# One transformer layer: retention, RWKV and attention mixers, then gated feed-forward

A Trainium2 kernel in Tile, and a series of changes to it. Each change is traced through the code, then its result is given.

The kernel runs one layer over 256 tokens and 2048 features, with features on partitions. Weights and modulation blocks arrive through one list, `stream_items`, and are consumed in that order; weight tiles and activations are each split into a high and a low float32r part, so each product takes three matmuls into PSUM. A single loop over 400 chunks of eight weight tiles issues the `in`, `out`, `up` and `down` projections (chunks 0 to 103, 104 to 135, 136 to 311 and 312 to 399), while generator tasks for the mixers advance between chunks and `hooks` run at set chunks. Tiles come from tagged pools, and a tile takes a slot of its tag at its first write, once an earlier holder's accesses are over. `finish` turns the mean square of the last residual into a reciprocal root, broadcasts it over partitions and stores the scaled output.

## The inputs

The reference program's inputs, by name, type and shape:

~~~text
x: float32 [1, 256, 2048]
c: float32 [1, 2048]
w_in: float32 [1, 2048, 6592]
w_out: float32 [1, 2048, 2048]
rwkv_mu: float32 [1, 1984]
rwkv_w0: float32 [1, 512]
rwkv_w_up: float32 [1, 96, 512]
rwkv_a0: float32 [1, 512]
rwkv_a_up: float32 [1, 96, 512]
rwkv_g_up: float32 [1, 256, 512]
rwkv_k_k: float32 [1, 512]
rwkv_k_a: float32 [1, 512]
rwkv_r_k: float32 [1, 8, 64]
rwkv_ln_w: float32 [1, 512]
rwkv_ln_b: float32 [1, 512]
w_ffn_up: float32 [1, 2048, 11264]
ffn_conv_w: float32 [1, 3, 11264]
ffn_conv_b: float32 [1, 11264]
w_ffn_down: float32 [1, 5632, 2048]
w_ada: float32 [1, 2048, 12288]
b_ada: float32 [1, 12288]
norm_mix: float32 [1, 2048]
norm_ffn: float32 [1, 2048]
norm_final: float32 [2048]
~~~

## The kernel

This version passes the check below. Parts that the changes do not touch are left out, as marked.

~~~python
import math
import numpy as np
import concourse.bass as bass
import concourse.tile as tile
from concourse import mybir
F32 = mybir.dt.float32
F32R = mybir.dt.float32r
I32 = mybir.dt.int32
AF = mybir.ActivationFunctionType
OP = mybir.AluOpType
AX = mybir.AxisListType
T = 256
D = 2048
NF = 16
DFF = 5632
NP = DFF // 128
EPS = 1e-6
GN_EPS = 64e-5
S_TILES = [12, 13, 14, 15, 4, 5, 6, 7]
W_TILES = [0, 1, 2, 3, 8, 9, 10, 11]
R_TILES = list(range(16, 28))
M_TILES = list(range(28, 52))
VISITS = (28, 12, 14)
UP_BEGUN = (22, 8, 4)
def spread(*lists):
    keyed = [((i + 0.5) / len(a), n, x) for n, a in enumerate(lists) for i, x in enumerate(a)]
    return [x for _, _, x in sorted(keyed, key=lambda v: v[:2])]
def weight_order():
    order = {}
    def build(m, visits, nk):
        left = {}
        out = []
        for t, ks in visits:
            n = left.get(t, nk)
            left[t] = n - len(ks)
            part = (3 if left[t] == 0 else 0) if n == nk else (2 if left[t] == 0 else 1)
            out += [(t, k, k == ks[0], k == ks[-1], part) for k in ks]
        assert not any(left.values())
        order[m] = out
    out, done = [], {}
    def visit(t, upto):
        a = done.get(t, 0)
        done[t] = upto
        if upto > a:
            part = 3 if upto - a == NF else 0 if a == 0 else 2 if upto == NF else 1
            out.extend((t, k, k == a, k == upto - 1, part) for k in range(a, upto))
    for f in range(4):
        out += [(t, f, f == 0, False, 3) for t in S_TILES] + [(t, f, f == 0, f == 3, 0) for t in W_TILES]
    for t in W_TILES:
        done[t] = 4
    others = R_TILES + M_TILES
    n1, m2, m3 = VISITS
    phases = [[(t, 4) for t in spread(others[:12], others[12:n1])],
              spread([(t, 8) for t in others[n1:]], [(t, 8) for t in others[:m2]]),
              [(t, 12) for t in W_TILES + others[:m3]]]
    for g, visits in enumerate(phases):
        for i in range(4):
            f = 4 * g + 4 + i
            n = len(visits)
            for t, k in visits[n * i // 4:n * (i + 1) // 4]:
                visit(t, k)
            out += [(t, f, False, f == NF - 1, 3) for t in S_TILES]
    for t in W_TILES + others:
        visit(t, NF)
    order["in"] = out
    K = lambda a, b: list(range(4 * a, 4 * b))
    early, rest = K(0, 1) + K(2, 3), K(3, 4)
    build("out", [(t, early) for t in range(8)] + [(t, early + rest) for t in range(8, NF)]
          + [(t, rest + K(1, 2)) for t in range(8)] + [(t, K(1, 2)) for t in range(8, NF)], NF)
    pairs = []
    n = 0
    for b in UP_BEGUN:
        pairs.append(list(range(n, n + b)))
        n += b
    v = [(t, K(0, g + 1)) for g in range(3) for i in pairs[g] for t in (i, NP + i)]
    whole = list(range(n, NP))
    last = spread(*pairs) + whole
    for i in last:
        g = next((g for g in range(3) if i in pairs[g]), -1)
        v += [(t, K(g + 1, 4)) for t in (i, NP + i)]
    build("up", v, NF)
    build("down", [(t, last) for t in range(NF)], NP)
    return order, {i: n for n, i in enumerate(last)}
ORDER, RANK = weight_order()
VEC = {}
# ... lines 86 to 91 left out
NVEC = _n
CST = {}
_n = 0
for _name, _w in (("ident", 128), ("mean", 1), ("one", 1), ("sel", 2), ("d16", 2), ("par", 2), ("blk", 128),
                  ("mask", 256), ("ndist", 256)):
    CST[_name] = (_n, _w)
    _n += _w
NCST = _n
def constants():
# ... lines 101 to 103 left out
    def put(name, a):
        o, w = CST[name]
        c[:, o:o + w] = a
    put("ident", p == i)
    put("blk", p // 64 == i // 64)
    same = p // 32 == i // 32
    put("mask", np.concatenate([same & (p < i), same & (p <= i)], 1))
    own = np.where(p >= i, -(p - i), -1e30)
    put("ndist", np.concatenate([-(128 + p - i), own], 1))
    put("mean", 1.0 / D)
    put("one", 1.0)
    put("sel", p // 64 == np.arange(2)[None, :])
    put("d16", (p % 32) // 16 == np.arange(2)[None, :])
    put("par", p % 2 == np.arange(2)[None, :])
    dec = np.zeros((128, 4, 256))
    j = np.arange(128)[:, None]
    t = np.arange(256)[None, :]
    for h in range(4):
        lg = math.log1p(-(2.0 ** (-5 - h)))
        dec[:, h] = np.where(t >= j, np.exp(lg * np.maximum(t - j, 0)), 0.0) * 64 ** -0.5
    return c.astype(np.float32), dec.reshape(128, -1).astype(np.float32)
ADA = {"mix_shift": 0, "mix_gain": 16, "g1": 32, "ffn_shift": 48, "ffn_gain": 64, "g2": 80}
RAWB, EXTRA, CONVB, AHEAD = 3, 2, 3, 2
LATE_ADA = (16, 4, 4, 2, 0, 7, 9, 6)
EARLY = 6
WAITS = (8, 20, 24)
TASKS = 5
LEAD = ((112, 0), (145, 8), (152, 6), (164, 4), (172, 3), (186, 1))
def trunk(tc, A):
    nc = tc.nc
    V, S, PE, G = nc.vector, nc.scalar, nc.tensor, nc.gpsimd
    from contextlib import ExitStack
    ctx = ExitStack()
    def pool(name, bufs, **kw):
        return ctx.enter_context(tc.tile_pool(name=name, bufs=bufs, **kw))
    const = pool("const", 1)
    arena = pool("arena", 30)
    stream = pool("stream", 1)
    small = pool("small", 1)
    region = ctx.enter_context(ExitStack())
    extra = region.enter_context(tc.tile_pool(name="extra", bufs=EXTRA))
    mixer, tail = [], []
    def new_stage(pools, name, **kw):
        region.close()
        pools.append(region.enter_context(tc.tile_pool(name=name, reuse_waits="tile", **kw)))
    psum = pool("psum", 1, space=bass.MemoryType.PSUM)
    count = [0]
    def nm(s):
        count[0] += 1
        return f"{s}{count[0]}"
    def s4(name, dt=F32):
        return arena.tile([128, 4, T], dt, tag="s4", name=nm(name))
    def s2(name, dt=F32):
        return mixer[0].tile([128, 512], dt, tag="s2", name=nm(name), bufs=5)
    def s1(name, dt=F32):
        return mixer[0].tile([128, T], dt, tag="s1", name=nm(name), bufs=7)
    def tiny(name, w, dt=F32, bufs=4):
        return small.tile([128, w], dt, tag=f"t{w}", name=nm(name), bufs=bufs)
    alive = [0]
    def done(n=1):
        alive[0] -= n
    def bank(name="bg"):
        alive[0] += 1
        return psum.tile([128, 512], F32, tag="bg", name=nm(name), bufs=4)
    def flat(ap):
        return ap.rearrange("p a b -> p (a b)")
    def rsqrt(x, w):
        y = tiny("rsy", w)
        a = tiny("rsa", w)
        yi = y.bitcast(I32)
        V.tensor_scalar(yi, x.bitcast(I32), 1, None, op0=OP.logical_shift_right)
        V.tensor_scalar(yi, yi, -1.0, float(0x5F3759DF), op0=OP.mult, op1=OP.add)
        for _ in range(3):
            V.scalar_tensor_tensor(a, y, -0.5, y, op0=OP.mult, op1=OP.mult)
            V.tensor_tensor(a, a, x, op=OP.mult)
            V.scalar_tensor_tensor(y, a, 1.5, y, op0=OP.add, op1=OP.mult)
        return y
    cst = const.tile([128, NCST], F32, name="cst")
    vec = const.tile([128, NVEC], F32, name="vec")
# ... lines 183 to 185 left out
    def K(name, a=0, b=None):
        o, w = CST[name]
        return cst[:, o + a:o + (w if b is None else b)]
    def vv(name, i=0, n=1):
        o, _ = VEC[name]
        return vec[:, o + i:o + i + n]
    ident = K("ident")
    XT = [s4("x") for _ in range(4)]
    for g in range(4):
        nc.sync.dma_start(XT[g], A["xT"][:, 4 * g:4 * g + 4, :])
    def mix(a, b):
        out = []
        n = max(len(a), 1)
        j = 0
        for i, x in enumerate(a):
            out.append(x)
            want = (i + 1) * len(b) // n
            out += b[j:want]
            j = want
        return out + b[j:]
    def ada(kind, fs):
        return [("ada", p, f) for f in fs for p in ((kind,) if kind[0] == "g" else (kind + "_shift", kind + "_gain"))]
    blk = {m: [("w", m, b) for b in range(len(ORDER[m]) // 16)] for m in ORDER}
    win, out, up, down = (blk[m] for m in ("in", "out", "up", "down"))
    def begun(m, f):
        return next(n for n, o in enumerate(ORDER[m]) if o[1] >= f) // 16
    stream_items = []
    for f in range(4):
        stream_items += ada("mix", [f]) + win[f:f + 1]
    cut = [begun("in", f) for f in range(4, NF)]
    for f in range(4, NF):
        part = win[4 if f == 4 else cut[f - 5]:cut[f - 4]]
        stream_items += mix(part[:-1], ada("mix", [f])) + part[-1:]
    n_extra = len(stream_items)
    n_lead = len(stream_items) + len(win) - cut[-1] + 16
    late = ada("g1", range(NF)) + ada("ffn", range(NF))
    cut_up = [begun("up", 4 * g) for g in range(4)]
    parts = [(win[cut[-1]:], 0)] + [(out[n:n + 5], 0) for n in range(0, 20, 5)]
    parts += [(up[cut_up[g]:cut_up[g + 1]], 2) for g in range(3)]
    for n, (part, after) in zip(LATE_ADA, parts):
        n_part = len(part) - after
        stream_items += mix(part[:n_part], late[:n]) + part[n_part:]
        late = late[n:]
    cut = cut_up
    stream_items += mix(up[cut[3]:-2], ada("g2", range(4))) + up[-2:]
    stream_items += mix(down[:30], ada("g2", range(4, NF))) + down[30:]
    raws = []
    kinds = []
    chunks = []
    loaded = [0]
    consumed = [0]
    def lead():
        c = len(chunks)
        return next((n for end, n in LEAD if c < end), 0)
    def place(it):
        n = loaded[0]
        held = [kinds[i] for i in range(consumed[0], n)]
        if it[0] == "w" and n >= n_lead and held.count("arena") < lead():
            return "arena", [flat(s4("raw")) for _ in range(2)]
        if held.count("raw") + held.count("extra") < RAWB + EXTRA * (n < n_extra):
            if n < n_extra and n % 5 in (1, 3):
                return "extra", [extra.tile([128, 2048], F32, tag="raw", name=nm("raw"))]
            return "raw", [stream.tile([128, 2048], F32, tag="raw", name=nm("raw"), bufs=RAWB)]
        return None
    def pump():
        while loaded[0] < len(stream_items):
            it = stream_items[loaded[0]]
            got = place(it)
            if got is None:
                return
            kinds.append(got[0])
            raws.append(got[1])
            src = A["w_" + it[1]][it[2]] if it[0] == "w" else A["w_ada"][ADA[it[1]] + it[2]]
            w = 2048 // len(got[1])
            for i, r in enumerate(got[1]):
                nc.sync.dma_start(r, src[:, w * i:w * i + w])
            loaded[0] += 1
            if loaded[0] == 9:
                nc.sync.dma_start(cst[:, csplit:], A["cst"][:, csplit:])
                nc.sync.dma_start(vec[:, vsplit:], A["vec"][:, vsplit:])
    pump()
    silu_c = const.tile([128, 16], F32, name="silu_c")
    S.activation(silu_c, vv("c", 0, 16), AF.Silu)
    cb = const.tile([128, D], F32, name="cb")
    def ybank(name):
        return psum.tile([128, 512], F32, tag="y", name=nm(name), bufs=1)
    def mean_square(x):
        acc = None
        for g in range(4):
            sq = s4("sq")
            S.activation(sq, x[g], AF.Square)
            if acc is None:
                acc = sq
            else:
                V.tensor_tensor(acc, acc, sq, op=OP.add)
        V.tensor_tensor(acc[:, 0:2], acc[:, 0:2], acc[:, 2:4], op=OP.add)
        V.tensor_tensor(acc[:, 0], acc[:, 0], acc[:, 1], op=OP.add)
        ms = ybank("ms")
        for h in range(2):
            PE.matmul(ms[:, h:h + 1], acc[:, 0, 128 * h:128 * h + 128], K("mean"), start=(h == 0), stop=True,
                      skip_group_check=True)
        return ms
    def norm_bcast(ms, name):
        m = tiny("m", 2)
        V.tensor_scalar(m, ms[:, 0:2], EPS, None, op0=OP.add)
        r = rsqrt(m, 2)
        out = ybank(name)
        for h in range(2):
            PE.matmul(out[:, 128 * h:128 * h + 128], r[:, h:h + 1].to_broadcast([128, 128]), ident,
                      start=True, stop=True)
        return out
    XN = {"mix": XT}
    RS = {}
    def norm_scale(ms, kind):
        ps = norm_bcast(ms, "rs")
        RS[kind] = small.tile([128, T], F32, tag="rs", name="rs_" + kind)
        S.copy(RS[kind], ps[:, 0:T])
    ms = mean_square(XT)
    for g in range(4):
        ps = psum.tile([128, 512], F32, tag="bg", name=nm("cb"), bufs=4)
        for j in range(4):
            PE.matmul(ps[:, 128 * j:128 * j + 128], silu_c[:, 4 * g + j:4 * g + j + 1].to_broadcast([128, 128]), ident,
                      start=True, stop=True)
        S.copy(cb[:, 512 * g:512 * g + 512], ps)
    norm_scale(ms, "mix")
    mod = {n: const.tile([128, NF], F32, name=f"mod_{n}") for n in ADA}
    bias1 = const.tile([128, 96], F32, name="bias1")
    V.tensor_scalar(bias1, vv("b_ada", 0, 96), 1.0, None, op0=OP.add)
    H = {}
    known = {}
    def ada_block(p, f, raw):
        m = mod[p][:, f:f + 1]
        V.scalar_tensor_tensor(raw, raw, 1.0, cb, op0=OP.mult, op1=OP.mult, accum_out=m)
        if p[-4:] == "gain":
            V.scalar_tensor_tensor(m, m, bias1[:, ADA[p] + f:ADA[p] + f + 1], vv("norm_" + p[:3], f), op0=OP.add,
                                   op1=OP.mult)
            known[p[:3]] = f + 1
            if p[:3] in XN:
                h_tile(p[:3], f)
        else:
            V.tensor_tensor(m, m, vv("b_ada", ADA[p] + f), op=OP.add)
    def split(g, sl, src):
        if g not in MX:
            MX[g] = s4("mxhi", F32R), s4("mxlo", F32R)
        hi, lo = (flat(x)[:, sl] if isinstance(sl, slice) else x[:, :, sl[0]] for x in MX[g])
        S.copy(hi, src)
        V.tensor_tensor(lo, src, hi.bitcast(F32), op=OP.subtract)
    def h_tile(kind, f):
        g, j = f // 4, f % 4
        if g not in H:
            H[g] = s4("hhi", F32R), s4("hlo", F32R)
        hi, lo = H[g]
        gain, shift = (mod[kind + n][:, f:f + 1] for n in ("_gain", "_shift"))
        xn = small.tile([128, T], F32, tag="xn", name=nm("xn"), bufs=2)
        V.scalar_tensor_tensor(xn, XN[kind][g][:, j], gain, RS[kind], op0=OP.mult, op1=OP.mult)
        S.activation(hi[:, j], xn, AF.Identity, bias=shift)
        V.scalar_tensor_tensor(lo[:, j], xn, shift, hi[:, j].bitcast(F32), op0=OP.add, op1=OP.subtract)
# ... lines 343 to 345 left out
    def convert_until(c):
        while len(chunks) <= c and pos[0] < len(stream_items):
# ... lines 348 to 351 left out
            else:
                half = half_of[0]
                hi = stream.tile([128, 8, 128], F32R, tag="hi", name=nm("hi"), bufs=CONVB)
                lo = stream.tile([128, 8, 128], F32R, tag="lo", name=nm("lo"), bufs=CONVB)
# ... lines 356 to 369 left out
    def group_tile(t):
        g = t // 4
        if g not in proj:
            proj[g] = s4(f"proj{g}_")
        return proj[g][:, t % 4]
    moba_tiles = {}
    def evac_in(t, part, ps):
        if t < 28:
            dst = group_tile(t)
# ... lines 379 to 396 left out
    MX = {}
    finished = set()
    def retention():
# ... lines 400 to 405 left out
        ss = const.tile([128, 8], F32, name="ret_ss")
        O = s4("ret_o")
# ... lines 408 to 502 left out
    def rwkv():
        omu = const.tile([128, 16], F32, name="omu")
        V.tensor_scalar(omu, vv("mu", 0, 16), -1.0, 1.0, op0=OP.mult, op1=OP.add)
        oka = const.tile([128, 4], F32, name="oka")
        V.tensor_scalar(oka, vv("k_a", 0, 4), -1.0, 1.0, op0=OP.mult, op1=OP.add)
        wua = arena.tile([128, 2, 512], F32, tag="s4", name="wua")
        S.copy(wua[:, 0, 0:1], proj[3][:, 3, 0:1])
        G.dma_start(wua, A["wua"])
        gup = arena.tile([128, 2, 512], F32, tag="s4", name="gup")
        S.copy(gup[:, 0, 0:1], proj[3][:, 3, 0:1])
        G.dma_start(gup, A["g_up"])
        def shift(grp):
            x = proj[grp]
            m = s4("rwm")
            for j in range(4):
                t = 4 * grp + j
                S.activation(m[:, j], x[:, j], AF.Copy, scale=omu[:, t:t + 1])
                V.scalar_tensor_tensor(m[:, j, 1:], x[:, j, 0:T - 1], vv("mu", t), m[:, j, 1:],
                                       op0=OP.mult, op1=OP.add)
            return m
# ... lines 523 to 584 left out
        PC = const.tile([128, 4, 8], F32, name="pc")
        R = [arena.tile([128, 8, 128], F32, tag="s4", name=f"R{h}") for h in range(2)]
        vT, bT, kT = (arena.tile([128, 2, 512], F32, tag="s4", name=n) for n in ("vT", "bT", "kT"))
# ... lines 588 to 645 left out
        X = {}
        YV = arena.tile([128, 2, 512], F32, tag="s4", name="yv")
# ... lines 648 to 722 left out
        bd = [arena.tile([128, 8, 128], F32, tag="s4", name=f"bd{h}") for h in range(2)]
# ... lines 724 to 770 left out
        U = arena.tile([128, 2, 512], F32, tag="s4", name="U")
        sb = mixer[0].tile([128, 4, 128], F32, name="sb")
        pcs = mixer[0].tile([128, 4, 128], F32, name="pcs")
        V.memset(sb, 0.0)
        mixed = s4("mix_rwkv")
        for h in range(2):
            y = psum.tile([128, 512], F32, tag="y", name=f"yps{h}", bufs=1)
            for hd in range(8):
                cs = slice(64 * hd, 64 * hd + 64)
                PE.matmul(y[:, cs], ident, YV[:, h, cs], start=(hd == 0), stop=False, skip_group_check=True)
            yield 2
            for q in range(4):
# ... lines 783 to 787 left out
                if c > 0:
                    ups = bank("u")
                    for f in range(4):
                        PE.matmul(ups[pb, 128 * f:128 * f + 128], M1[:, f, ts], sb[:, f], start=True, stop=True)
                    for f in range(4):
                        PE.matmul(y[pb, 128 * f:128 * f + 128], Rt[:, f, ts], sb[:, f], start=False, stop=False,
                                  skip_group_check=True)
                if c < 7:
                    sp = bank("sp")
                    for f in range(4):
                        fs = slice(128 * f, 128 * f + 128)
                        PE.matmul(sp[:, fs], kT[pb, h, fs], vT[pb, h, fs], start=(f == 0), stop=False,
                                  skip_group_check=True)
                if c > 0:
                    V.tensor_tensor(uu, ups[pb].rearrange("p (a b) -> p a b", a=8), u0, op=OP.add)
                    done()
                    if c < 7:
                        for f in range(4):
                            S.activation(pcs[:, f], sb[:, f], AF.Copy, scale=PC[:, f, c:c + 1])
                else:
                    V.tensor_copy(uu, u0)
                yield
                if c < 7:
                    for f in range(4):
                        fs = slice(128 * f, 128 * f + 128)
                        PE.matmul(sp[:, fs], bT[pb, h, fs], U[pb, h, fs], start=False, stop=True,
                                  skip_group_check=True)
                    spv = sp.rearrange("p (a b) -> p a b", a=4)
                    for e in range(2):
                        eb = slice(64 * e, 64 * e + 64)
                        es = slice(64 * e, 64 * e + 64)
                        if c > 0:
                            V.tensor_tensor(sb[eb, :, es], spv[eb, :, es], pcs[eb, :, es], op=OP.add)
                        else:
                            V.tensor_copy(sb[eb, :, es], spv[eb, :, es])
                    done()
                yield 2 * (q < 3)
            for hd in range(8):
                PE.matmul(y[:, 64 * hd:64 * hd + 64], X[h, hd // 4][:, hd % 4, 128:256],
                          U[:, h, 64 * hd:64 * hd + 64], start=False, stop=True, skip_group_check=True)
            yield
            y8 = y.rearrange("p (a b) -> p a b", a=8)
            mean = tiny("mean", 8)
            V.tensor_reduce(mean, y8, axis=AX.X, op=OP.add)
            V.tensor_scalar(mean, mean, -1.0 / 64, None, op0=OP.mult)
            yc = s2("yc")
            yc8 = yc.rearrange("p (a b) -> p a b", a=8)
            V.tensor_tensor(yc8, y8, mean[:, :, None].to_broadcast([128, 8, 64]), op=OP.add)
            sq = s2("sq")
            S.activation(sq, yc, AF.Square, scale=0.125)
            yield
            var = tiny("var", 8)
            V.tensor_reduce(var, sq.rearrange("p (a b) -> p a b", a=8), axis=AX.X, op=OP.add)
            V.tensor_scalar(var, var, GN_EPS, None, op0=OP.add)
            rstd = rsqrt(var, 8)
            V.tensor_tensor(yc8, yc8, rstd[:, :, None].to_broadcast([128, 8, 64]), op=OP.mult)
            yield 1
            yt = bank("yt")
            for f in range(4):
                PE.transpose(yt[:, 128 * f:128 * f + 128], yc[:, 128 * f:128 * f + 128], ident)
            yield
            sl = slice(128 * h, 128 * h + 128)
            for f in range(4):
                dst = mixed[:, f, sl]
                V.scalar_tensor_tensor(dst, yt[:, 128 * f:128 * f + 128], vv("ln_w", f), bv[:, f, sl],
                                       op0=OP.mult, op1=OP.add)
                V.scalar_tensor_tensor(dst, dst, vv("ln_b", f), gate[:, f, sl], op0=OP.add, op1=OP.mult)
            done()
            split(1, (sl,), mixed[:, :, sl])
            yield
        finished.add(1)
    x1 = []
    def step(t):
        try:
            need = next(t)
            return (t, need or 0)
        except StopIteration:
            return None
    def run_tasks(n):
        for i in range(n):
            head = first_task[0]
            if head and alive[0] + head[1] <= 3 and (i % 2 == 0 and not hold - finished or not tasks):
                first_task[0] = step(head[0])
                continue
            for i, (t, need) in enumerate(tasks):
                if alive[0] + need <= 3:
                    break
            else:
                if head and alive[0] + head[1] <= 3:
                    first_task[0] = step(head[0])
                continue
            tasks.pop(i)
            again = step(t)
            if again:
                tasks.append(again)
    def run_until(ready):
        while not ready():
            run_tasks(1)
    def out_start():
        for g in range(4):
            x = s4("x1")
            S.copy(x[:, 0, 0:1], mod["g1"][:, NF - 1:])
            G.dma_start(x, A["xT"][:, 4 * g:4 * g + 4, :])
            x1.append(x)
        for g in (0, 2):
            run_until(lambda: g in finished)
    def wait_for(g):
        run_until(lambda: g in finished)
    def evac_out(t, part, ps):
        dst = x1[t // 4][:, t % 4]
        V.scalar_tensor_tensor(dst, ps, mod["g1"][:, t:t + 1], dst, op0=OP.mult, op1=OP.add)
        if part == 2:
            if t:
                norm_sum()
            norm_acc(t, dst)
    norm = {}
    def norm_acc(t, x):
        sq = small.tile([128, T], F32, tag="xn", name=nm("nsq"), bufs=2)
        S.activation(sq, x, AF.Square)
        norm.setdefault("sq", []).append(sq)
    def norm_sum(last=False):
        while len(norm["sq"]) > (not last):
            t = norm["n"] = norm.get("n", -1) + 1
            if t == 0:
                norm["ps"] = psum.tile([128, 512], F32, tag="y", name=nm("nps"), bufs=1)
            sq = norm["sq"].pop(0)
            for h in range(2):
                PE.matmul(norm["ps"][:, h:h + 1], sq[:, 128 * h:128 * h + 128], K("mean"), start=(t + h == 0),
                          stop=(t == NF - 1), skip_group_check=True)
    XG = []
    c0 = const.tile([128, 2 * EARLY], F32, name="c0")
    def ffn_early():
        new_stage(tail, "tail", bufs=4)
        hi, lo = (tail[0].tile([128, 4, T + 2], F32R, tag="gt", name=n) for n in ("xghi", "xglo"))
        XG.extend((hi, lo))
        gain, shift = mod["ffn_gain"], mod["ffn_shift"]
        for f in range(4):
            S.activation(hi[:, f, 0:T], x1[0][:, f], AF.Copy, scale=gain[:, f:f + 1])
            V.scalar_tensor_tensor(lo[:, f, 0:T], x1[0][:, f], gain[:, f:f + 1], hi[:, f, 0:T].bitcast(F32),
                                   op0=OP.mult, op1=OP.subtract)
        sh = shift[:, 0:4, None].to_broadcast([128, 4, 2])
        S.copy(hi[:, :, T:], sh)
        V.tensor_tensor(lo[:, :, T:], sh, hi[:, :, T:].bitcast(F32), op=OP.subtract)
    def ffn_start():
        norm_sum(True)
        norm_scale(norm["ps"], "ffn")
        XN["ffn"] = x1
        H.clear()
        for f in range(known["ffn"]):
            hooks.setdefault(first_up + H_LAG + f // 2, []).append(lambda f=f: h_tile("ffn", f))
    def scale_early():
        for i in range(EARLY // 2):
            V.tensor_tensor(UP[i], UP[i], RS["ffn"][:, None, :].to_broadcast([128, 4, T]), op=OP.mult)
    GT = {}
    uv = {}
    UP = {}
    def evac_up(t, part, ps):
        i = t % NP
        if part == 0:
            if i // 2 not in UP:
                UP[i // 2] = s4("up")
            S.copy(UP[i // 2][:, 2 * (i % 2) + t // NP], ps[:, 0:T])
            if i < EARLY:
                S.copy(c0[:, 2 * i + t // NP:2 * i + t // NP + 1], ps[:, T:T + 1])
                if i == EARLY - 1 and t >= NP:
                    scale_early()
            return
        if part < 3:
            sb = UP[i // 2][:, 2 * (i % 2) + t // NP]
            if i < EARLY:
                j = 2 * i + t // NP
                V.scalar_tensor_tensor(sb, ps, c0[:, j:j + 1], sb, op0=OP.add, op1=OP.add)
            else:
                V.tensor_tensor(sb, ps, sb, op=OP.add)
            ps = sb
        u = tail[0].tile([128, T], F32, tag="u", name=nm("u"), bufs=5)
        S.activation(u, ps, AF.Identity, scale=vv("cw2", t), bias=vv("cb", t))
        V.scalar_tensor_tensor(u[:, 1:], ps[:, 0:T - 1], vv("cw1", t), u[:, 1:], op0=OP.mult, op1=OP.add)
        V.scalar_tensor_tensor(u[:, 2:], ps[:, 0:T - 2], vv("cw0", t), u[:, 2:], op0=OP.mult, op1=OP.add)
        if t < NP:
            uv[t] = u
            return
        S.activation(u, u, AF.Silu)
        v = uv.pop(i)
        V.tensor_tensor(v, v, u, op=OP.mult)
        g, j = RANK[i] // 4, RANK[i] % 4
        if g not in GT:
            first = lambda n: tail[0].tile([128, 4, T], F32R, tag="gt", name=nm(n))
            GT[g] = (first("ghi"), first("glo")) if g < 2 else (s4("ghi", F32R), s4("glo", F32R))
        hi, lo = GT[g]
        S.copy(hi[:, j], v)
        V.tensor_tensor(lo[:, j], v, hi[:, j].bitcast(F32), op=OP.subtract)
    def evac_down(t, part, ps):
        dst = x1[t // 4][:, t % 4]
        V.scalar_tensor_tensor(dst, ps, mod["g2"][:, t:t + 1], dst, op0=OP.mult, op1=OP.add)
        if t == 0:
            norm["acc"] = small.tile([128, T], F32, tag="rs", name="final_sq")
            S.activation(norm["acc"], dst, AF.Square)
        else:
            sq = small.tile([128, T], F32, tag="xn", name=nm("nsq"), bufs=2)
            S.activation(sq, dst, AF.Square)
            V.tensor_tensor(norm["acc"], norm["acc"], sq, op=OP.add)
        S.activation(dst, dst, AF.Copy, scale=vv("norm_final", t))
    def finish():
        ps = bank("ms")
        for h in range(2):
            PE.matmul(ps[:, h:h + 1], norm["acc"][:, 128 * h:128 * h + 128], K("mean"), start=(h == 0), stop=True,
                      skip_group_check=True)
        rs = norm_bcast(ps, "rs3")
        for g in range(4):
            V.tensor_tensor(x1[g], x1[g], rs[:, None, 0:T].to_broadcast([128, 4, T]), op=OP.mult)
            nc.sync.dma_start(A["outT"][:, 4 * g:4 * g + 4, :], x1[g])
    def operands(m, k):
        src = H if m in ("in", "up") else MX if m == "out" else GT
        if m == "down":
            k = RANK[k]
        hi, lo = src[k // 4]
        return hi[:, k % 4], lo[:, k % 4]
    evac = {"in": evac_in, "out": evac_out, "up": evac_up, "down": evac_down}
    n_chunks = sum(len(w) for w in ORDER.values()) // 8
    H_LAG = 2
    first_mix = next(n for n, o in enumerate(ORDER["in"]) if o[4] == 2) // 8 + 1
    first_out = len(ORDER["in"]) // 8
    first_up = first_out + len(ORDER["out"]) // 8
    first_down = first_up + len(ORDER["up"]) // 8
    hooks.setdefault(first_mix, []).append(lambda: new_stage(mixer, "mixer", bufs=1))
    hooks.setdefault(first_out, []).append(out_start)
    hooks.setdefault(first_out + WAITS[0], []).append(lambda: wait_for(3))
    hooks.setdefault(first_out + WAITS[1], []).append(lambda: wait_for(1))
    hooks.setdefault(first_out + WAITS[2], []).append(ffn_early)
    hooks.setdefault(first_up, []).append(ffn_start)
    opened, both, pair, turn = {}, {}, [None], [0]
    for c in range(n_chunks):
        convert_until(c + AHEAD)
        for f in hooks.pop(c, []):
            f()
        m, base, whi, wlo = chunks[c]
        ready = []
        for j in range(8):
            t, k, first, last, part = ORDER[m][base + j]
            if first:
                spare = c >= first_up
                turn[0] += 1
                if m == "in" and k == 0 and t in S_TILES + W_TILES:
                    if t % 2 == 0:
                        tag, n = ("bg", 4) if t in S_TILES else ("mm", 3) if t != W_TILES[-2] else ("y", 1)
                        pair[0] = psum.tile([128, 512], F32, tag=tag, name=nm("pair"), bufs=n)
                    both[t] = pair[0]
                    opened[t] = pair[0][:, T * (t % 2):T * (t % 2) + T]
                elif spare and turn[0] % 2:
                    opened[t] = psum.tile([128, 512], F32, tag="bg", name=nm("mm"), bufs=4)
                else:
                    opened[t] = psum.tile([128, 512], F32, tag="mm", name=nm("mm"), bufs=3)
            early = m == "up" and t % NP < EARLY and k < 4
            ps = opened[t][:, 0:T + 2] if early else opened[t][:, 0:T]
            hi, lo = (x[:, k] for x in XG) if early else operands(m, k)
            two = t in both
            PE.matmul(ps, whi[:, j], hi, start=first and not (two and t % 2), stop=False, skip_group_check=two)
            PE.matmul(ps, whi[:, j], lo, start=False, stop=False, skip_group_check=two)
            PE.matmul(ps, wlo[:, j], hi, start=False, stop=last, skip_group_check=two)
            if last:
                del opened[t]
                if not two:
                    ready.append((t, part, ps))
                elif t % 2:
                    ready.append((t - 1, part, both.pop(t)))
                    del both[t - 1]
        for t, part, ps in ready:
            evac[m](t, part, ps)
        run_tasks(TASKS)
    finish()
    ctx.close()
_INS = ["vec", "cst", "dec", "xT", "w_ada", "w_in", "w_out", "w_up", "w_down", "wua", "g_up"]
def layouts(inputs):
    f = {k: np.asarray(v) for k, v in inputs.items()}
    fm = lambda a: np.ascontiguousarray(a.reshape(-1, 128).T)
    a = {}
    a["xT"] = np.ascontiguousarray(f["x"][0].T.reshape(NF, 128, T).transpose(1, 0, 2))
    mu = np.zeros((16, 128), np.float32)
    m0 = f["rwkv_mu"][0]
# ... lines 1068 to 1089 left out
    def cut(w, order, kt):
        n = w.shape[1] // 128
        t = w.reshape(kt, 128, n, 128)
        ks = np.array([o[1] for o in order])
        ts = np.array([o[0] for o in order])
        blocks = t[ks, :, ts, :].reshape(-1, 16, 128, 128)
        return np.ascontiguousarray(blocks.transpose(0, 2, 1, 3)).reshape(-1, 128, 2048)
# ... lines 1097 to 1104 left out
    p[:, 3584:] = q
    a["w_in"] = cut(p, ORDER["in"], NF)
    a["w_out"] = cut(f["w_out"][0], ORDER["out"], NF)
    a["w_up"] = cut(f["w_ffn_up"][0], ORDER["up"], NF)
    a["w_down"] = cut(f["w_ffn_down"][0], ORDER["down"], NP)
    return a
def kernel(**inputs):
    import concourse.bacc as bacc
    from concourse.bass_utils import run_bass_kernel_spmd
    nc = bacc.Bacc("TRN2", target_bir_lowering=False, num_devices=1)
    arrays = layouts(inputs)
    A = {n: nc.dram_tensor(n, arrays[n].shape, F32, kind="ExternalInput").ap() for n in _INS}
    A["outT"] = nc.dram_tensor("outT", (128, NF, T), F32, kind="ExternalOutput").ap()
    with tile.TileContext(nc) as tc:
        trunk(tc, A)
    r = run_bass_kernel_spmd(nc, [arrays], core_ids=[0])
    o = np.asarray(r.results[0]["outT"])
    return np.ascontiguousarray(o.transpose(2, 1, 0)).reshape(1, T, D)
~~~

## The check

Each version is built for the chip and then run in the instruction-level simulator with its race detector on. The run must end, and the outputs must be finite and agree with the reference within bounds. A version can fail by a data race (a PSUM bank conflict among them), a semaphore race, a deadlock, NaN or inf, wrong values, a read of memory that it has not written, or a refusal by the build. The simulator fills memory that was never written with NaN and refuses most reads of bytes that still belong to an earlier tile. Tile gives a tile its slot at its first write; tiles of one tag take their slots in the order in which the code first writes them, while other ready work may be reordered; a deadlock over slots is found when the kernel is built.

## Change 1, to the kernel above

~~~diff
--- before.py
+++ after.py
@@ -20,7 +20,7 @@
 W_TILES = [0, 1, 2, 3, 8, 9, 10, 11]
 R_TILES = list(range(16, 28))
 M_TILES = list(range(28, 52))
-VISITS = (28, 12, 14)
+VISITS = (30, 20, 17)
 UP_BEGUN = (22, 8, 4)
 def spread(*lists):
     keyed = [((i + 0.5) / len(a), n, x) for n, a in enumerate(lists) for i, x in enumerate(a)]
@@ -124,11 +124,11 @@
     return c.astype(np.float32), dec.reshape(128, -1).astype(np.float32)
 ADA = {"mix_shift": 0, "mix_gain": 16, "g1": 32, "ffn_shift": 48, "ffn_gain": 64, "g2": 80}
 RAWB, EXTRA, CONVB, AHEAD = 3, 2, 3, 2
-LATE_ADA = (16, 4, 4, 2, 0, 7, 9, 6)
-EARLY = 6
-WAITS = (8, 20, 24)
+LATE_ADA = (18, 2, 4, 2, 0, 7, 7, 8)
+EARLY = 8
+WAITS = (7, 20, 28)
 TASKS = 5
-LEAD = ((112, 0), (145, 8), (152, 6), (164, 4), (172, 3), (186, 1))
+LEAD = ((116, 0), (145, 8), (152, 6), (164, 4), (172, 3), (186, 1))
 def trunk(tc, A):
     nc = tc.nc
     V, S, PE, G = nc.vector, nc.scalar, nc.tensor, nc.gpsimd
@@ -215,7 +215,7 @@
     cut = [begun("in", f) for f in range(4, NF)]
     for f in range(4, NF):
         part = win[4 if f == 4 else cut[f - 5]:cut[f - 4]]
-        stream_items += mix(part[:-1], ada("mix", [f])) + part[-1:]
+        stream_items += part + ada("mix", [f]) if f == 4 else mix(part[:-1], ada("mix", [f])) + part[-1:]
     n_extra = len(stream_items)
     n_lead = len(stream_items) + len(win) - cut[-1] + 16
     late = ada("g1", range(NF)) + ada("ffn", range(NF))
@@ -897,23 +897,21 @@
         dst = x1[t // 4][:, t % 4]
         V.scalar_tensor_tensor(dst, ps, mod["g1"][:, t:t + 1], dst, op0=OP.mult, op1=OP.add)
         if part == 2:
-            if t:
-                norm_sum()
             norm_acc(t, dst)
     norm = {}
     def norm_acc(t, x):
-        sq = small.tile([128, T], F32, tag="xn", name=nm("nsq"), bufs=2)
-        S.activation(sq, x, AF.Square)
-        norm.setdefault("sq", []).append(sq)
-    def norm_sum(last=False):
-        while len(norm["sq"]) > (not last):
-            t = norm["n"] = norm.get("n", -1) + 1
-            if t == 0:
-                norm["ps"] = psum.tile([128, 512], F32, tag="y", name=nm("nps"), bufs=1)
-            sq = norm["sq"].pop(0)
-            for h in range(2):
-                PE.matmul(norm["ps"][:, h:h + 1], sq[:, 128 * h:128 * h + 128], K("mean"), start=(t + h == 0),
-                          stop=(t == NF - 1), skip_group_check=True)
+        if t == 0:
+            norm["acc"] = small.tile([128, T], F32, tag="rs", name=nm("acc"))
+            S.activation(norm["acc"], x, AF.Square)
+        else:
+            sq = small.tile([128, T], F32, tag="xn", name=nm("nsq"), bufs=2)
+            S.activation(sq, x, AF.Square)
+            G.tensor_tensor(norm["acc"], norm["acc"], sq, op=OP.add)
+    def norm_mean(ps):
+        for h in range(2):
+            PE.matmul(ps[:, h:h + 1], norm["acc"][:, 128 * h:128 * h + 128], K("mean"), start=(h == 0), stop=True,
+                      skip_group_check=True)
+        return ps
     XG = []
     c0 = const.tile([128, 2 * EARLY], F32, name="c0")
     def ffn_early():
@@ -929,8 +927,7 @@
         S.copy(hi[:, :, T:], sh)
         V.tensor_tensor(lo[:, :, T:], sh, hi[:, :, T:].bitcast(F32), op=OP.subtract)
     def ffn_start():
-        norm_sum(True)
-        norm_scale(norm["ps"], "ffn")
+        norm_scale(norm_mean(ybank("nps")), "ffn")
         XN["ffn"] = x1
         H.clear()
         for f in range(known["ffn"]):
@@ -980,23 +977,15 @@
     def evac_down(t, part, ps):
         dst = x1[t // 4][:, t % 4]
         V.scalar_tensor_tensor(dst, ps, mod["g2"][:, t:t + 1], dst, op0=OP.mult, op1=OP.add)
-        if t == 0:
-            norm["acc"] = small.tile([128, T], F32, tag="rs", name="final_sq")
-            S.activation(norm["acc"], dst, AF.Square)
-        else:
-            sq = small.tile([128, T], F32, tag="xn", name=nm("nsq"), bufs=2)
-            S.activation(sq, dst, AF.Square)
-            V.tensor_tensor(norm["acc"], norm["acc"], sq, op=OP.add)
+        norm_acc(t, dst)
         S.activation(dst, dst, AF.Copy, scale=vv("norm_final", t))
     def finish():
-        ps = bank("ms")
-        for h in range(2):
-            PE.matmul(ps[:, h:h + 1], norm["acc"][:, 128 * h:128 * h + 128], K("mean"), start=(h == 0), stop=True,
-                      skip_group_check=True)
+        rs = norm_bcast(norm_mean(bank("ms")), "rs3")
         rs = norm_bcast(ps, "rs3")
-        for g in range(4):
-            V.tensor_tensor(x1[g], x1[g], rs[:, None, 0:T].to_broadcast([128, 4, T]), op=OP.mult)
-            nc.sync.dma_start(A["outT"][:, 4 * g:4 * g + 4, :], x1[g])
+        for a, b in ((0, 1), (1, 4), (4, 8), (8, 12), (12, 16)):
+            x = x1[a // 4][:, a % 4:(b - 1) % 4 + 1]
+            V.tensor_tensor(x, x, rs[:, None, 0:T].to_broadcast([128, b - a, T]), op=OP.mult)
+            nc.sync.dma_start(A["outT"][:, a:b, :], x)
     def operands(m, k):
         src = H if m in ("in", "up") else MX if m == "out" else GT
         if m == "down":
~~~

The change reorders the input-projection visits and weight stream, retunes `LATE_ADA`, `EARLY`, `WAITS` and `LEAD`, accumulates squares on GPSIMD in `norm["acc"]`, and rewrites `finish` with sliced output. Two things are to be checked: whether `norm["acc"]` and `RS["ffn"]` hold their shared `rs` slot in disjoint lifetimes, and whether the `ps` that `finish` passes to `norm_bcast` holds the final mean square.

`small` is `pool("small", 1)`, so the tag `rs` has one slot. Tile 0's second `out` visit is items 160 to 167, so `norm["acc"]` is first written after chunk 124's matmuls. At chunk 136 `ffn_start` reads it in `norm_mean`, and `S.copy(RS[kind], ps[:, 0:T])` needs that result through `rsqrt` and a matmul. The second accumulator starts in chunk 317, after the up projection has ended with its reads of `RS["ffn"]`. The lifetimes are disjoint.

`finish` no longer assigns `ps`, so `norm_bcast(ps, "rs3")` takes the name from `trunk`. Its last binding there is `for t, part, ps in ready:` in chunk 399: tile 15 of the down projection. Columns 0:2 are 256 signed sums, not a mean square, and the first call's `rs` is overwritten.

In `rsqrt`, a sum between about -0.93 and -0.23 shifts to an integer above `0x5F3759DF`. The subtraction leaves -1 to -0x7FFFFF, which read as float32 is NaN in `y`, and the three Newton steps keep it.

Verdict: it produces NaN or inf.

Result: the version produced NaN or inf.

~~~text
NonfiniteError: rsy2008_15128 has 3 nan elements, 1.171875%
~~~

## Change 2, to the kernel above

~~~diff
--- before.py
+++ after.py
@@ -20,7 +20,7 @@
 W_TILES = [0, 1, 2, 3, 8, 9, 10, 11]
 R_TILES = list(range(16, 28))
 M_TILES = list(range(28, 52))
-VISITS = (28, 12, 14)
+VISITS = (30, 20, 17)
 UP_BEGUN = (22, 8, 4)
 def spread(*lists):
     keyed = [((i + 0.5) / len(a), n, x) for n, a in enumerate(lists) for i, x in enumerate(a)]
@@ -215,7 +215,7 @@
     cut = [begun("in", f) for f in range(4, NF)]
     for f in range(4, NF):
         part = win[4 if f == 4 else cut[f - 5]:cut[f - 4]]
-        stream_items += mix(part[:-1], ada("mix", [f])) + part[-1:]
+        stream_items += part + ada("mix", [f]) if f == 4 else mix(part[:-1], ada("mix", [f])) + part[-1:]
     n_extra = len(stream_items)
     n_lead = len(stream_items) + len(win) - cut[-1] + 16
     late = ada("g1", range(NF)) + ada("ffn", range(NF))
@@ -897,23 +897,21 @@
         dst = x1[t // 4][:, t % 4]
         V.scalar_tensor_tensor(dst, ps, mod["g1"][:, t:t + 1], dst, op0=OP.mult, op1=OP.add)
         if part == 2:
-            if t:
-                norm_sum()
             norm_acc(t, dst)
     norm = {}
     def norm_acc(t, x):
-        sq = small.tile([128, T], F32, tag="xn", name=nm("nsq"), bufs=2)
-        S.activation(sq, x, AF.Square)
-        norm.setdefault("sq", []).append(sq)
-    def norm_sum(last=False):
-        while len(norm["sq"]) > (not last):
-            t = norm["n"] = norm.get("n", -1) + 1
-            if t == 0:
-                norm["ps"] = psum.tile([128, 512], F32, tag="y", name=nm("nps"), bufs=1)
-            sq = norm["sq"].pop(0)
-            for h in range(2):
-                PE.matmul(norm["ps"][:, h:h + 1], sq[:, 128 * h:128 * h + 128], K("mean"), start=(t + h == 0),
-                          stop=(t == NF - 1), skip_group_check=True)
+        if t == 0:
+            norm["acc"] = small.tile([128, T], F32, tag="rs", name=nm("acc"))
+            S.activation(norm["acc"], x, AF.Square)
+        else:
+            sq = small.tile([128, T], F32, tag="xn", name=nm("nsq"), bufs=2)
+            S.activation(sq, x, AF.Square)
+            (V if t == NF - 1 else G).tensor_tensor(norm["acc"], norm["acc"], sq, op=OP.add)
+    def norm_mean(ps):
+        for h in range(2):
+            PE.matmul(ps[:, h:h + 1], norm["acc"][:, 128 * h:128 * h + 128], K("mean"), start=(h == 0), stop=True,
+                      skip_group_check=True)
+        return ps
     XG = []
     c0 = const.tile([128, 2 * EARLY], F32, name="c0")
     def ffn_early():
@@ -929,8 +927,7 @@
         S.copy(hi[:, :, T:], sh)
         V.tensor_tensor(lo[:, :, T:], sh, hi[:, :, T:].bitcast(F32), op=OP.subtract)
     def ffn_start():
-        norm_sum(True)
-        norm_scale(norm["ps"], "ffn")
+        norm_scale(norm_mean(ybank("nps")), "ffn")
         XN["ffn"] = x1
         H.clear()
         for f in range(known["ffn"]):
~~~

The change alters `VISITS` and the stream order at `f == 4`, and replaces the per-tile `norm_sum` matmuls with a running sum in `norm["acc"]`, reduced once by `norm_mean`. Two things are to be checked: whether `norm["acc"]` takes the single `rs` slot only between the last read of `RS["mix"]` and the first write of `RS["ffn"]`, and whether `h_tile` writes tile 4 before any matmul reads it.

`RS["mix"]`, `norm["acc"]` and `RS["ffn"]` all carry `tag="rs"` in `small`, which has one slot. `h_tile` reads `RS["mix"]`, and the `in` matmuls of chunks 0 to 103 need all sixteen columns it writes, so its last call for `mix` precedes chunk 104. `norm["acc"]` is first written at tile 0's second `out` visit, items 160 to 167, which is chunk 124. Its last addition falls in chunk 135. At chunk 136 `norm_mean` reads it, and the `S.copy` into `RS["ffn"]` depends on that result. The slot passes along in that order.

The conditional expression covers the whole of `part + ada("mix", [f])`. The first item with k of 4 follows 64 opening items and `visits[0:7]` of four items each: index 92, in block 5. So `cut[0]` is 5 and `part` is `win[4:5]`, items 64 to 79, all with k below 4. In `stream_items`, `win[4]` stands at 12, the shift and gain blocks of tile 4 at 13 and 14, and `win[5]` at 15. Index 92 comes out of `win[5]`, so `h_tile` writes tile 4 first.

Verdict: it passes the check.

Result: the version passed the check.

## Change 3, on top of change 2

~~~diff
--- before.py
+++ after.py
@@ -124,11 +124,11 @@
     return c.astype(np.float32), dec.reshape(128, -1).astype(np.float32)
 ADA = {"mix_shift": 0, "mix_gain": 16, "g1": 32, "ffn_shift": 48, "ffn_gain": 64, "g2": 80}
 RAWB, EXTRA, CONVB, AHEAD = 3, 2, 3, 2
-LATE_ADA = (16, 4, 4, 2, 0, 7, 9, 6)
-EARLY = 6
-WAITS = (8, 20, 24)
+LATE_ADA = (18, 2, 4, 2, 0, 7, 7, 8)
+EARLY = 8
+WAITS = (7, 20, 28)
 TASKS = 5
-LEAD = ((112, 0), (145, 8), (152, 6), (164, 4), (172, 3), (186, 1))
+LEAD = ((116, 0), (145, 8), (152, 6), (164, 4), (172, 3), (186, 1))
 def trunk(tc, A):
     nc = tc.nc
     V, S, PE, G = nc.vector, nc.scalar, nc.tensor, nc.gpsimd
@@ -977,23 +977,14 @@
     def evac_down(t, part, ps):
         dst = x1[t // 4][:, t % 4]
         V.scalar_tensor_tensor(dst, ps, mod["g2"][:, t:t + 1], dst, op0=OP.mult, op1=OP.add)
-        if t == 0:
-            norm["acc"] = small.tile([128, T], F32, tag="rs", name="final_sq")
-            S.activation(norm["acc"], dst, AF.Square)
-        else:
-            sq = small.tile([128, T], F32, tag="xn", name=nm("nsq"), bufs=2)
-            S.activation(sq, dst, AF.Square)
-            V.tensor_tensor(norm["acc"], norm["acc"], sq, op=OP.add)
+        norm_acc(t, dst)
         S.activation(dst, dst, AF.Copy, scale=vv("norm_final", t))
     def finish():
-        ps = bank("ms")
-        for h in range(2):
-            PE.matmul(ps[:, h:h + 1], norm["acc"][:, 128 * h:128 * h + 128], K("mean"), start=(h == 0), stop=True,
-                      skip_group_check=True)
-        rs = norm_bcast(ps, "rs3")
-        for g in range(4):
-            V.tensor_tensor(x1[g], x1[g], rs[:, None, 0:T].to_broadcast([128, 4, T]), op=OP.mult)
-            nc.sync.dma_start(A["outT"][:, 4 * g:4 * g + 4, :], x1[g])
+        rs = norm_bcast(norm_mean(bank("ms")), "rs3")
+        for a, b in ((0, 1), (1, 4), (4, 8), (8, 12), (12, 16)):
+            x = x1[a // 4][:, a % 4:(b - 1) % 4 + 1]
+            V.tensor_tensor(x, x, rs[:, None, 0:T].to_broadcast([128, b - a, T]), op=OP.mult)
+            nc.sync.dma_start(A["outT"][:, a:b, :], x)
     def operands(m, k):
         src = H if m in ("in", "up") else MX if m == "out" else GT
         if m == "down":
~~~

The change retunes `LATE_ADA`, `EARLY`, `WAITS` and `LEAD`, has `evac_down` call `norm_acc`, and makes `finish` scale and store the output in five slices. Two things are to be checked: whether `scale_early` finds every `UP` tile it multiplies already written, and unscaled, with `EARLY` at 8, and whether the second `norm["acc"]` is first written only after the last read of `RS["ffn"]` in their shared slot.

`order["up"]` opens with visits t = 0, 44, 1, 45 and so on, four items each with part 0. The sixteenth is t = 51, so i is 7 in chunk 143. By then sixteen `S.copy` calls have filled four columns in each of `UP[0]` to `UP[3]`, and `EARLY // 2` is 4. The condition `i == EARLY - 1 and t >= NP` with part 0 holds once. The first visits take 400 items, so the additions of `ps` and `c0` start no earlier than chunk 186, after the scaling. Every tile is written, and scaled once.

`RS["ffn"]` is read by `scale_early` in chunk 143 and by `h_tile`. `LATE_ADA` puts 26 late items before `up` and 7, 7 and 8 into its first three parts: 48, all of `late`. The last of them precedes `up` block 25, where k first reaches 12. The second `norm["acc"]` is first written when `evac_down` handles tile 0, whose 44 items end in chunk 317. It shares the single `rs` slot, so its `S.activation` takes the slot after those reads.

Verdict: it passes the check.

Result: the version passed the check.

## Change 4, on top of change 3

~~~diff
--- before.py
+++ after.py
@@ -20,7 +20,7 @@
 W_TILES = [0, 1, 2, 3, 8, 9, 10, 11]
 R_TILES = list(range(16, 28))
 M_TILES = list(range(28, 52))
-VISITS = (30, 20, 17)
+VISITS = (28, 12, 14)
 UP_BEGUN = (22, 8, 4)
 def spread(*lists):
     keyed = [((i + 0.5) / len(a), n, x) for n, a in enumerate(lists) for i, x in enumerate(a)]
@@ -124,11 +124,11 @@
     return c.astype(np.float32), dec.reshape(128, -1).astype(np.float32)
 ADA = {"mix_shift": 0, "mix_gain": 16, "g1": 32, "ffn_shift": 48, "ffn_gain": 64, "g2": 80}
 RAWB, EXTRA, CONVB, AHEAD = 3, 2, 3, 2
-LATE_ADA = (18, 2, 4, 2, 0, 7, 7, 8)
-EARLY = 8
-WAITS = (7, 20, 28)
+LATE_ADA = (16, 4, 4, 2, 0, 7, 9, 6)
+EARLY = 6
+WAITS = (8, 20, 24)
 TASKS = 5
-LEAD = ((116, 0), (145, 8), (152, 6), (164, 4), (172, 3), (186, 1))
+LEAD = ((112, 0), (145, 8), (152, 6), (164, 4), (172, 3), (186, 1))
 def trunk(tc, A):
     nc = tc.nc
     V, S, PE, G = nc.vector, nc.scalar, nc.tensor, nc.gpsimd
@@ -906,7 +906,7 @@
         else:
             sq = small.tile([128, T], F32, tag="xn", name=nm("nsq"), bufs=2)
             S.activation(sq, x, AF.Square)
-            (V if t == NF - 1 else G).tensor_tensor(norm["acc"], norm["acc"], sq, op=OP.add)
+            G.tensor_tensor(norm["acc"], norm["acc"], sq, op=OP.add)
     def norm_mean(ps):
         for h in range(2):
             PE.matmul(ps[:, h:h + 1], norm["acc"][:, 128 * h:128 * h + 128], K("mean"), start=(h == 0), stop=True,
@@ -981,6 +981,7 @@
         S.activation(dst, dst, AF.Copy, scale=vv("norm_final", t))
     def finish():
         rs = norm_bcast(norm_mean(bank("ms")), "rs3")
+        rs = norm_bcast(ps, "rs3")
         for a, b in ((0, 1), (1, 4), (4, 8), (8, 12), (12, 16)):
             x = x1[a // 4][:, a % 4:(b - 1) % 4 + 1]
             V.tensor_tensor(x, x, rs[:, None, 0:T].to_broadcast([128, b - a, T]), op=OP.mult)
~~~

The change returns the schedule constants to their original values, puts every `norm["acc"]` addition on GPSIMD, and adds a second `norm_bcast` call in `finish`. Two things are to be checked: whether the `ps` that the second call reads is the bank holding the final mean square, and whether the kept stream order at `f == 4` still has `h_tile` write tile 4 before its first matmul.

In the version it starts from, `finish` holds no variable `ps`, and the added line does not assign one. `norm_bcast(ps, "rs3")` therefore reads the `ps` of `trunk`, last bound by `for t, part, ps in ready:`. The order lists hold 3200 items, 400 chunks, and chunk 399 leaves down-projection tile 15 there. `norm_bcast` adds `EPS` to columns 0:2 of it, 256 signed sums for two tokens. For a sum between about -0.93 and -0.23, the shifted bits exceed `0x5F3759DF` by at most 0x7FFFFF, so the negative integer in `yi` reads as NaN in `y`. The matmul against `ident` sums over 128 partitions, so one NaN times zero reaches every token of its half. The correct `rs` from the line above is discarded.

With `VISITS` at 28, `visits[0:7]` again gives 28 items after the first 64, so k of 4 first stands at index 92, in block 5. The gain block of tile 4 is stream position 14 and `win[5]` is 15. That order holds; `finish` alone produces the NaN.

Verdict: it produces NaN or inf.

Result: the version produced NaN or inf.

~~~text
NonfiniteError: rsy2000_15107 has 3 nan elements, 1.171875%
~~~

## Change 5, on top of change 3

~~~diff
--- before.py
+++ after.py
@@ -20,7 +20,7 @@
 W_TILES = [0, 1, 2, 3, 8, 9, 10, 11]
 R_TILES = list(range(16, 28))
 M_TILES = list(range(28, 52))
-VISITS = (30, 20, 17)
+VISITS = (28, 12, 14)
 UP_BEGUN = (22, 8, 4)
 def spread(*lists):
     keyed = [((i + 0.5) / len(a), n, x) for n, a in enumerate(lists) for i, x in enumerate(a)]
@@ -124,11 +124,11 @@
     return c.astype(np.float32), dec.reshape(128, -1).astype(np.float32)
 ADA = {"mix_shift": 0, "mix_gain": 16, "g1": 32, "ffn_shift": 48, "ffn_gain": 64, "g2": 80}
 RAWB, EXTRA, CONVB, AHEAD = 3, 2, 3, 2
-LATE_ADA = (18, 2, 4, 2, 0, 7, 7, 8)
-EARLY = 8
-WAITS = (7, 20, 28)
+LATE_ADA = (16, 4, 4, 2, 0, 7, 9, 6)
+EARLY = 6
+WAITS = (8, 20, 24)
 TASKS = 5
-LEAD = ((116, 0), (145, 8), (152, 6), (164, 4), (172, 3), (186, 1))
+LEAD = ((112, 0), (145, 8), (152, 6), (164, 4), (172, 3), (186, 1))
 def trunk(tc, A):
     nc = tc.nc
     V, S, PE, G = nc.vector, nc.scalar, nc.tensor, nc.gpsimd
@@ -215,7 +215,7 @@
     cut = [begun("in", f) for f in range(4, NF)]
     for f in range(4, NF):
         part = win[4 if f == 4 else cut[f - 5]:cut[f - 4]]
-        stream_items += part + ada("mix", [f]) if f == 4 else mix(part[:-1], ada("mix", [f])) + part[-1:]
+        stream_items += mix(part[:-1], ada("mix", [f])) + part[-1:]
     n_extra = len(stream_items)
     n_lead = len(stream_items) + len(win) - cut[-1] + 16
     late = ada("g1", range(NF)) + ada("ffn", range(NF))
@@ -906,7 +906,7 @@
         else:
             sq = small.tile([128, T], F32, tag="xn", name=nm("nsq"), bufs=2)
             S.activation(sq, x, AF.Square)
-            (V if t == NF - 1 else G).tensor_tensor(norm["acc"], norm["acc"], sq, op=OP.add)
+            V.tensor_tensor(norm["acc"], norm["acc"], sq, op=OP.add)
     def norm_mean(ps):
         for h in range(2):
             PE.matmul(ps[:, h:h + 1], norm["acc"][:, 128 * h:128 * h + 128], K("mean"), start=(h == 0), stop=True,
~~~

The change returns the schedule constants and the `f == 4` stream order to their original values and puts every `norm["acc"]` addition on the vector engine. Two things are to be checked: whether `norm["acc"]`, `RS["mix"]` and `RS["ffn"]` use the single `rs` slot in non-overlapping lifetimes, and whether `ffn_early`, at chunk offset 24, finds all of `x1[0]` final and its gains and shifts computed.

The tag `rs` has one slot, and its tiles are first written in code order: `RS["mix"]`, `norm["acc"]`, `RS["ffn"]`, and the second `norm["acc"]`. `h_tile` reads `RS["mix"]` for the sixteen columns that chunks 0 to 103 multiply. The first accumulator runs from chunk 124 to 135, and its matmuls in `norm_mean` feed the chain that ends in the `S.copy` into `RS["ffn"]` at chunk 136. `scale_early` and `h_tile` read that one during `up`, which ends at chunk 311, and `evac_down` starts the last `rs` tile in chunk 317. Each holder's final access precedes the next first write.

In `out`, the first visits take 64 and 96 items, and tiles 0 to 3 then take eight items each, 160 to 191. Their final `evac_out` follows chunk offset 23, and the hook at offset 24 is called before that chunk's matmuls. `LATE_ADA` places 16 + 4 + 4 late items up to `out[5:10]`: sixteen `g1` and eight `ffn`, the shifts and gains of tiles 0 to 3. `out[10]` yields offsets 20 and 21, so all eight are computed.

Verdict: it passes the check.

Result: the version passed the check.

## Change 6, on top of change 3

~~~diff
--- before.py
+++ after.py
@@ -20,7 +20,7 @@
 W_TILES = [0, 1, 2, 3, 8, 9, 10, 11]
 R_TILES = list(range(16, 28))
 M_TILES = list(range(28, 52))
-VISITS = (30, 20, 17)
+VISITS = (28, 12, 14)
 UP_BEGUN = (22, 8, 4)
 def spread(*lists):
     keyed = [((i + 0.5) / len(a), n, x) for n, a in enumerate(lists) for i, x in enumerate(a)]
@@ -215,7 +215,7 @@
     cut = [begun("in", f) for f in range(4, NF)]
     for f in range(4, NF):
         part = win[4 if f == 4 else cut[f - 5]:cut[f - 4]]
-        stream_items += part + ada("mix", [f]) if f == 4 else mix(part[:-1], ada("mix", [f])) + part[-1:]
+        stream_items += mix(part[:-1], ada("mix", [f])) + part[-1:]
     n_extra = len(stream_items)
     n_lead = len(stream_items) + len(win) - cut[-1] + 16
     late = ada("g1", range(NF)) + ada("ffn", range(NF))
@@ -906,7 +906,7 @@
         else:
             sq = small.tile([128, T], F32, tag="xn", name=nm("nsq"), bufs=2)
             S.activation(sq, x, AF.Square)
-            (V if t == NF - 1 else G).tensor_tensor(norm["acc"], norm["acc"], sq, op=OP.add)
+            V.tensor_tensor(norm["acc"], norm["acc"], sq, op=OP.add)
     def norm_mean(ps):
         for h in range(2):
             PE.matmul(ps[:, h:h + 1], norm["acc"][:, 128 * h:128 * h + 128], K("mean"), start=(h == 0), stop=True,
@@ -981,10 +981,10 @@
         S.activation(dst, dst, AF.Copy, scale=vv("norm_final", t))
     def finish():
         rs = norm_bcast(norm_mean(bank("ms")), "rs3")
-        for a, b in ((0, 1), (1, 4), (4, 8), (8, 12), (12, 16)):
-            x = x1[a // 4][:, a % 4:(b - 1) % 4 + 1]
-            V.tensor_tensor(x, x, rs[:, None, 0:T].to_broadcast([128, b - a, T]), op=OP.mult)
-            nc.sync.dma_start(A["outT"][:, a:b, :], x)
+        rs = norm_bcast(ps, "rs3")
+        for g in range(4):
+            V.tensor_tensor(x1[g], x1[g], rs[:, None, 0:T].to_broadcast([128, 4, T]), op=OP.mult)
+            nc.sync.dma_start(A["outT"][:, 4 * g:4 * g + 4, :], x1[g])
     def operands(m, k):
         src = H if m in ("in", "up") else MX if m == "out" else GT
         if m == "down":
~~~

The change restores the original `VISITS` and `f == 4` stream order, moves the `norm["acc"]` additions to the vector engine, and makes `finish` call `norm_bcast` twice and store four whole tiles. Two things are to be checked: whether the retained `LATE_ADA`, `EARLY`, `WAITS` and `LEAD` fit the restored visit order within the `arena` slots, and whether the `ps` read in `finish` holds the final mean square.

`place` gives a weight block two `arena` tiles only while fewer than `lead()` such blocks are held. The kept `LEAD` returns 0 until 116 chunks are converted and then at most 8, which is 16 of the 30 slots. `VISITS` reorders the 832 input items without changing their count, and the kept `LATE_ADA` still places 48 late items. These constants set the order and time of loads; none makes the name `ps` in `finish` denote the mean-square bank.

`finish` now has `norm_bcast(ps, "rs3")` with no assignment to `ps` in its body. The name is `trunk`'s, and its last binding is `for t, part, ps in ready:` in chunk 399, whose one entry is tile 15 of the down projection. Columns 0:2 hold 256 projection sums of either sign. The mean square lies in the bank from `bank("ms")`, and only the overwritten first `rs` used it.

`rsqrt` then subtracts the shifted bits from `0x5F3759DF`. For sums from about -0.93 to -0.23 the result lies between -0x7FFFFF and -1, whose bits are a NaN. `y` starts as NaN and stays so.

Verdict: it produces NaN or inf.

Result: the version produced NaN or inf.

~~~text
NonfiniteError: rsy1997_15106 has 3 nan elements, 1.171875%
~~~
